# A change to a kernel

A Trainium2 kernel in Tile. Each change is traced through the code before it is run; then its result is given, and at the end why.

## The inputs

From the reference program:

~~~python
D_MODEL = 1024
BATCH = 1
SEQ = 1024
DEPTH = 1
PLE_DIM = 256
D_POOL = D_MODEL // 2
POOL_WINDOWS = (2, 4, 8, 16)
N_POOL_GROUPS = len(POOL_WINDOWS)
POOL_GROUP_DIM = D_POOL // N_POOL_GROUPS
SB_HEADS = 8
SB_HEAD_DIM = 64
D_SB = SB_HEADS * SB_HEAD_DIM
Q_BLOCK = 128
D_FF = ((8 * D_MODEL // 3 + 255) // 256) * 256
D_IN = D_POOL + 3 * D_SB + 2 * D_MODEL
RMS_EPS = 1e-6
kernel_name = "hybrid_pool_stickbreaking_gated_block"
_drawn_inputs = setup_inputs
def setup_inputs(seed: int = 0) -> dict:
    key = jax.random.key(seed)
    ks = jax.random.split(key, 20)
    f32 = jnp.float32
    def nrm(k, shape, fan_in):
        return jax.random.normal(k, shape, f32) * (fan_in ** -0.5)
    def gain(k, shape):
        return jnp.ones(shape, f32) + 0.02 * jax.random.normal(k, shape, f32)
    return {
        "x": jax.random.normal(ks[0], (BATCH, SEQ, D_MODEL), f32),
        "p": jax.random.normal(ks[1], (DEPTH, BATCH, SEQ, PLE_DIM), f32),
        "norm_mix": gain(ks[2], (DEPTH, D_MODEL)),
        "w_in": nrm(ks[3], (DEPTH, D_MODEL, D_IN), D_MODEL),
        "w_pool": nrm(ks[4], (DEPTH, N_POOL_GROUPS, POOL_GROUP_DIM, POOL_GROUP_DIM), POOL_GROUP_DIM),
        "pool_scale": gain(ks[5], (DEPTH, D_POOL)),
        "w_branch_a": nrm(ks[6], (DEPTH, D_POOL, D_MODEL), D_POOL),
        "w_branch_b": nrm(ks[7], (DEPTH, D_SB, D_MODEL), D_SB),
        "w_out": nrm(ks[8], (DEPTH, D_MODEL, D_MODEL), D_MODEL),
        "norm_ffn": gain(ks[9], (DEPTH, D_MODEL)),
        "w_ffn_gate": nrm(ks[10], (DEPTH, D_MODEL, D_FF), D_MODEL),
        "w_ffn_up": nrm(ks[11], (DEPTH, D_MODEL, D_FF), D_MODEL),
        "w_ffn_down": nrm(ks[12], (DEPTH, D_FF, D_MODEL), D_FF),
        "norm_ple": gain(ks[13], (DEPTH, D_MODEL)),
        "w_ple_gate": nrm(ks[14], (DEPTH, D_MODEL, D_MODEL), D_MODEL),
        "w_ple_proj": nrm(ks[15], (DEPTH, PLE_DIM, D_MODEL), PLE_DIM),
        "norm_final": gain(ks[16], (D_MODEL,)),
    }
def setup_inputs(seed=0):
    import zlib
    import numpy as np
    out = dict(_drawn_inputs(seed))
    spreads = {}
    factors = {'norm_mix': 4.624,
     'pool_scale': 6.54,
     'norm_ffn': 14.136,
     'norm_ple': 200.0,
     'norm_final': 23.438,
     'w_ple_gate': 23.144,
     'p': 8.0,
     'w_ple_proj': 8.0}
    for name, (base, spread) in spreads.items():
        noise = np.random.default_rng([zlib.crc32(name.encode()), seed]).standard_normal(out[name].shape)
        drawn = base * np.exp(spread * noise) if base else spread * noise
        out[name] = __import__('jax').numpy.asarray(drawn.astype(out[name].dtype))
    for name, factor in factors.items():
        out[name] = (out[name] * factor).astype(out[name].dtype)
    return out
~~~

## The kernel

This version passes the check below. Parts that the changes do not touch are left out, as marked.

~~~python
from contextlib import ExitStack
import concourse.bass as bass
import concourse.tile as tile
from concourse import mybir
from concourse.masks import make_identity
from concourse._compat import with_exitstack
F32 = mybir.dt.float32
F32R = mybir.dt.float32r
I32 = mybir.dt.int32
AF = mybir.ActivationFunctionType
ALU = mybir.AluOpType
PSUM = bass.MemoryType.PSUM
DRAM = bass.MemoryType.DRAM
P = 128
S = 1024
D = 1024
KT = D // P
DFF = 2816
FT = DFF // P
H = 8
HD = 64
EPS = 1e-6
HALF = 512
WINDOWS = (2, 4, 8, 16)
LAG = 1
AVLAG = 2
ATB = 7
NPT = 3
FILL_BIAS = 2
FILL_A = 0.8
FILL_END = 8
WARM = 8
EMB = (4, 3, 2, 2)
NEV = 8
NRAW = 6
DOWN = ("b11", "b21", "t2", "t1", "t3", "b22", "t4")
@with_exitstack
def hybrid_block(ctx, tc, xT, pT, gains, pscale, w_u, w_qk, w_v, w_ga, w_gb, w_pool, w_a, w_b,
                 w_out, w_gate, w_up, w_down, w_pg, w_pp, out):
    nc = tc.nc
    def pool(name, bufs=1, **kw):
        return tc.tile_pool(name=name, bufs=bufs, reuse_waits="tile", **kw)
    const = ctx.enter_context(pool("const"))
    dram = ctx.enter_context(tc.tile_pool(name="dram", bufs=1, space=DRAM))
    g_sb = const.tile([P, 4 * KT], F32, name="g_sb")
    nc.sync.dma_start(g_sb, gains)
    ones = const.tile([P, P], F32, name="ones")
    nc.vector.memset(ones, 1.0 / D)
    warm = const.tile([P, 1], F32, name="warm")
    nc.scalar.copy(warm, ones[:, :1])
    ident = const.tile([P, P], F32, name="ident")
    ps_sb = const.tile([P, 4], F32, name="ps_sb")
    rcnt = const.tile([P, 16], F32, name="rcnt")
    def gain(n, kt):
        return g_sb[:, n * KT + kt:n * KT + kt + 1]
    def hs(h):
        return slice(h * HALF, (h + 1) * HALF)
    def weight(src, cols):
        raw = wp.tile([P, D], F32, name="wraw")
        hi = wp.tile([P, D], F32R, name="whi")
        lo = wp.tile([P, D], F32R, name="wlo")
        nc.sync.dma_start(raw[:, :cols], src)
        for c in range(0, cols, HALF):
            cs = slice(c, c + HALF)
            split(hi[:, cs], lo[:, cs], raw[:, cs])
        return hi, lo
    def mm3(ps, w, x, first, last, onto=False):
        nc.tensor.matmul(ps, w[0], x[0], start=first, stop=False, skip_group_check=onto)
        nc.tensor.matmul(ps, w[0], x[1], start=False, stop=False, skip_group_check=onto)
        nc.tensor.matmul(ps, w[1], x[0], start=False, stop=last, skip_group_check=onto)
    def col(w, k):
        return w[0][:, k * P:(k + 1) * P], w[1][:, k * P:(k + 1) * P]
    def part(x, sl):
        return x[0][:, sl], x[1][:, sl]
    def steps(ps, w, x, sl, n=KT):
        for k in range(n):
            mm3(ps, col(w, k), part(x[k], sl), k == 0, k == n - 1)
            yield
    def project(ps, w, x, sl, n=KT):
        for _ in steps(ps, w, x, sl, n):
            pass
    def split(hi, lo, src, eng=None):
        nc.scalar.copy(hi, src)
        (eng or nc.vector).tensor_sub(lo, src, hi)
    def split_gain(hi, lo, src, g):
        nc.scalar.activation(hi, src, AF.Copy, scale=g)
        nc.vector.scalar_tensor_tensor(lo, src, g, hi, ALU.mult, ALU.subtract)
    def inv_rms(ps, acc, n, y):
        for t in range(n):
            nc.tensor.matmul(ps[:, t:t + 1], acc[:, t * P:(t + 1) * P], ones[:, :1], start=True, stop=True)
        a = const.tile([P, KT], F32, name="nrm_a", bufs=2)[:, :n]
        t = const.tile([P, KT], F32, name="nrm_t", bufs=2)[:, :n]
        nc.vector.tensor_scalar(a, ps[:, :n], EPS, None, ALU.add)
        nc.vector.tensor_scalar(y.bitcast(I32), a.bitcast(I32), -0.5, float(0x5f3759df), ALU.mult, ALU.add)
        for _ in range(3):
            nc.vector.tensor_mul(t, a, y)
            nc.vector.scalar_tensor_tensor(t, t, -0.5, y, ALU.mult, ALU.mult)
            nc.vector.scalar_tensor_tensor(y, t, 1.5, y, ALU.add, ALU.mult)
    def diagonal(diag, y, n):
        for t in range(n):
            nc.vector.tensor_scalar(diag[:, t * P:(t + 1) * P], ident, y[:, t:t + 1], float(D), ALU.mult, ALU.mult)
    def stat(psp, acc, n, diag):
        y = const.tile([P, KT], F32, name="nrm_y", bufs=2)[:, :n]
        inv_rms(psp.tile([P, HALF], F32, name="mm"), acc, n, y)
        diagonal(diag, y, n)
        return diag
    def spread(psp, diag, n):
        ps = psp.tile([P, HALF], F32, name="mm")[:, :n * P]
        nc.tensor.matmul(ps, ones, diag, start=True, stop=True)
        return ps
    def new_pair():
        return xhp.tile([P, S], F32R, name="xs"), xhp.tile([P, S], F32R, name="xs")
    def move(dst, src):
        nc.sync.dma_start(*(x.bitcast(F32) if x.dtype == F32R else x for x in (dst, src)))
    scr = lambda name, shape, dt=F32: dram.tile(shape, dt, name=name)
    d_q = [scr(f"d_q{i}", [2, P, S]) for i in range(4)]
# ... lines 117 to 120 left out
    d_g = [scr(f"d_g{i}", [P, S]) for i in range(KT)]
    d_e = [scr(f"d_e{i}", [P, S]) for i in range(KT)]
    d_o = {i: {n: scr(f"d_{n}{i}", [P, S]) for n in DOWN} for i in range(1, FT // 2 - 1)}
    d_l = [[scr(f"d_l{e}{h}", [P, S]) for h in range(2)] for e in range(2)]
    icol = const.tile([P, KT], F32, name="icol")
    ph1 = ctx.enter_context(ExitStack())
    p1c = ph1.enter_context(pool("p1c"))
    inv = p1c.tile([P, S], F32, name="inv")
# ... lines 129 to 136 left out
    u = [up.tile([P, S], F32, name=f"u{g}") for g in range(4)]
    xs = []
    wu = []
    with pool("start") as st:
        acc = st.tile([P, S], F32, name="acc")
        ps = ps8.tile([P, HALF], F32, name="mm")
        for _ in range(WARM):
            nc.tensor.matmul(ps[:, :P], ones, ones, start=True, stop=True)
        banks = [[ps8.tile([P, HALF], F32, name="mm") for _ in range(2)] for _ in range(3)]
        for k in range(KT):
            xt = st.tile([P, S], F32, name="xt", bufs=3)
            w = st.tile([P, HALF], F32, name="wraw", bufs=3)
            wh = st.tile([P, HALF], F32R, name=f"wuh{k}")
            wl = st.tile([P, HALF], F32R, name=f"wul{k}")
            pair = new_pair()
            if k == 0:
                nc.sync.dma_start(xt[:, hs(0)], xT[k][:, hs(0)])
                nc.sync.dma_start(w, w_u[k])
                nc.sync.dma_start(xt[:, hs(1)], xT[k][:, hs(1)])
                make_identity(nc, ident)
                split_gain(*part(pair, hs(0)), xt[:, hs(0)], gain(0, k))
                split(wh, wl, w)
                split_gain(*part(pair, hs(1)), xt[:, hs(1)], gain(0, k))
            else:
                nc.sync.dma_start(xt, xT[k])
                nc.sync.dma_start(w, w_u[k])
                split_gain(*pair, xt, gain(0, k))
                split(wh, wl, w)
            xs.append(pair)
            wu.append((wh, wl))
            for h in range(2):
                for m in range(3):
                    mm3(banks[m][h], col(wu[k], m), part(xs[k], hs(h)), k == 0, k == KT - 1)
            if k == 0:
                nc.scalar.activation(acc, xt, AF.Square)
            else:
                sq = st.tile([P, S], F32, name="sqx", bufs=2)
                nc.scalar.activation(sq, xt, AF.Square)
                nc.gpsimd.tensor_tensor(acc, acc, sq, ALU.add)
        nc.sync.dma_start(ps_sb, pscale)
        for c in range(1, 16):
            nc.gpsimd.memset(rcnt[:, 15 - c:16 - c], 1.0 / c)
        inv_rms(ps8.tile([P, HALF], F32, name="mm"), acc, KT, icol)
        dg = [st.tile([P, HALF], F32, name="diag", bufs=2) for _ in range(2)]
        for h in range(2):
            diagonal(dg[h], icol[:, 4 * h:4 * h + 4], 4)
        b3 = []
        for h in range(2):
            ps3 = ps8.tile([P, HALF], F32, name="mm")
            for k in range(KT):
                mm3(ps3, col(wu[k], 3), part(xs[k], hs(h)), k == 0, k == KT - 1)
                if k == 4:
                    nc.scalar.copy(inv[:, hs(h)], spread(ps8, dg[h], 4))
            b3.append(ps3)
            if h == 0:
                for m in range(3):
                    nc.vector.tensor_mul(u[m][:, hs(0)], banks[m][0], inv[:, hs(0)])
        for m in range(3):
            nc.vector.tensor_mul(u[m][:, hs(1)], banks[m][1], inv[:, hs(1)])
        for h in range(2):
            nc.vector.tensor_mul(u[3][:, hs(h)], b3[h], inv[:, hs(h)])
    def to_qk(pool, psp, i):
        dst = d_q[i] if i < 4 else d_k[i - 4]
        w = weight(w_qk[i], D)
        yield
        for h in range(2):
            ps = psp.tile([P, HALF], F32, name="mm")
            yield from steps(ps, w, xs, hs(h))
            f = tmp.tile([P, HALF], F32, name="ev")
            hi = pool.tile([P, HALF], F32R, name="evh")
            lo = pool.tile([P, HALF], F32R, name="evl")
            nc.vector.tensor_mul(f, ps, inv[:, hs(h)])
            split(hi, lo, f)
            move(dst[0, :, hs(h)], hi)
            move(dst[1, :, hs(h)], lo)
# ... lines 212 to 215 left out
    raw = abp.tile([P, 4 * P], F32, name="wpraw")
    wph = abp.tile([P, 4 * P], F32R, name="wph")
    wpl = abp.tile([P, 4 * P], F32R, name="wpl")
    nc.sync.dma_start(raw, w_pool)
    split(wph, wpl, raw)
    def pool_mix(g, w):
        cur, step = u[g], 1
        while step < w:
            nxt = abp.tile([P, S], F32, name="win", bufs=2)
# ... lines 225 to 227 left out
        po = abp.tile([P, S], F32, name="win", bufs=2)
        n = S - w + 1
        nc.vector.scalar_tensor_tensor(po[:, :n], cur[:, :n], 1.0 / w, u[g][:, :n], ALU.mult, ALU.subtract)
        nc.vector.tensor_mul(po[:, n:], cur[:, n:], rcnt[:, 16 - w:15])
        nc.vector.tensor_sub(po[:, n:], po[:, n:], u[g][:, n:])
        pl = (abp.tile([P, S], F32R, name="plh", bufs=2), abp.tile([P, S], F32R, name="pll", bufs=2))
        split(*pl, po)
        y = (yp.tile([P, S], F32R, name=f"yah{g}"), yp.tile([P, S], F32R, name=f"yal{g}"))
        for h in range(2):
            ps = ps8.tile([P, HALF], F32, name="mm")
            mm3(ps, col((wph, wpl), g), part(pl, hs(h)), True, True)
            split_gain(*part(y, hs(h)), ps, ps_sb[:, g:g + 1])
        ya.append(y)
    def run(x):
        for _ in x:
            pass
# ... lines 244 to 251 left out
    vb = [ps8.tile([P, HALF], F32, name="mm") for _ in range(KT)]
# ... lines 253 to 259 left out
    for tt in range(KT):
        vs = abp.tile([P, H, 2, HD], F32R, name="vs", bufs=2)
# ... lines 262 to 267 left out
    def gate(psp, w, h):
        ps = psp.tile([P, HALF], F32, name="mm")
        yield from steps(ps, w, xs, hs(h))
        f = tmp.tile([P, HALF], F32, name="ev")
        sg = tmp.tile([P, HALF], F32, name="sg")
        nc.vector.tensor_mul(f, ps, inv[:, hs(h)])
        nc.scalar.activation(sg, f, AF.Sigmoid)
        return sg
    def gate_a(psp, pool, m):
        w = weight(w_ga[m], D)
        yield
        for h in range(2):
            t = pool.tile([P, HALF], F32, name="ta", bufs=1)
            nc.sync.dma_start(t, d_t[m][:, hs(h)])
            sg = yield from gate(psp, w, h)
            nc.vector.tensor_mul(sg, sg, t)
            nc.sync.dma_start(d_m[m][:, hs(h)], sg)
    def gate_b(psp, m):
        w = weight(w_gb[m], D)
        yield
        for h in range(2):
            sg = yield from gate(psp, w, h)
            nc.sync.dma_start(d_g[m][:, hs(h)], sg)
# ... lines 291 to 293 left out
    def head_loads(h):
        pr, o = h // 2, (h % 2) * HD
        q = hlp.tile([P, S], F32R, name="hq")
        kh = hlp.tile([P, S], F32R, name="hkh")
        kl = hlp.tile([P, S], F32R, name="hkl")
        v = hlp.tile([P, KT, P], F32R, name="hv")
# ... lines 300 to 307 left out
    for m in range(KT):
# ... lines 309 to 311 left out
        for h in range(2):
            ps = ps8.tile([P, HALF], F32, name="mm")
            project(ps, w, ya, hs(h), 4)
            t = tmp.tile([P, HALF], F32, name=("ev", "sg")[h])
# ... lines 316 to 321 left out
    yb = [ybp.tile([P, S], F32, name=f"yb{i}") for i in range(4)]
    with att, pool("att", 2) as ap, ExitStack() as pss:
# ... lines 324 to 327 left out
        def scores(ld, qt):
# ... lines 329 to 331 left out
            z = psz.tile([P, S], F32, name="z")
# ... lines 333 to 341 left out
            b = ap.tile([P, S], F32, name="beta", bufs=LAG + 1)
            r = ap.tile([P, S], F32, name="fail")
# ... lines 344 to 351 left out
        def new_ats(nb):
            ats = [(ap.tile([P, 2, 2 * P], F32R, name="ath", bufs=ATB),
                    ap.tile([P, 2, 2 * P], F32R, name="atl", bufs=ATB)) for _ in range(nb // 2)]
            for x in ats[0]:
                nc.gpsimd.memset(x[:, 0, P:].bitcast(F32), 0.0)
            return ats
        def turn(b, qt, ats):
            e = qt % 2
            for c in range(0, KT - qt, 4):
                nblk = min(4, KT - qt - c)
                pt = pst.tile([P, 4, P], F32, name="pt")
# ... lines 363 to 372 left out
        def values(ld, j, ats, av):
            v = ld[3]
            nb = KT - 2 * j
            for bi in range(nb):
                ah, al = ats[bi // 2]
                nc.tensor.matmul(av, v[:, 2 * j + bi, :], ah[:, bi % 2, :], start=bi == 0, stop=False)
                nc.tensor.matmul(av, v[:, 2 * j + bi, :], al[:, bi % 2, :], start=False, stop=bi == nb - 1)
        def att_out(h, hh, av):
            o = (h % 2) * HD
            own, oth = slice(o, o + HD), slice(HD - o, 2 * HD - o)
            y = ap.tile([P, HALF], F32, name="yo")
            nc.scalar.copy(y[own, :], av[oth, :])
            nc.vector.tensor_add(yb[h // 2][own, hs(hh)], av[own, :], y[own, :])
        def fillers():
            for i in (2, 6, 3, 7):
                yield from to_qk(ap, psm, i)
            for m in range(KT):
                yield from gate_a(psm, ap, m)
            for m in range(KT):
                yield from gate_b(psm, m)
        fill = fillers()
        state = {"owed": 0.0, "left": 4 * 17 + 16 * 17}
        next(fill)
        def spend(x):
            state["owed"] += x
            while state["owed"] >= 1 and state["left"] > FILL_END:
                state["owed"] -= 1
                state["left"] -= 1
                next(fill, None)
        slots = [(h, qt) for h in range(H) for qt in range(KT)]
        made, avs, ats = {}, {}, {}
        rate = (state["left"] - FILL_END) / sum(KT - qt + FILL_BIAS for _, qt in slots)
        def do_turn(i):
            h, qt = slots[i]
            if qt % 2 == 0:
                ats[h, qt // 2] = new_ats(KT - qt)
            turn(made.pop(i), qt, ats[h, qt // 2])
        def do_values(i):
            h, qt = slots[i]
            if qt % 2 == 0:
                return
            j = qt // 2
            if j % 2 == 0:
                avs[h] = pso.tile([P, HALF], F32, name="av")
            values(loads[h], j, ats.pop((h, j)), avs[h][:, (j % 2) * 2 * P:(j % 2 + 1) * 2 * P])
            if j % 2 == 1:
                att_out(h, j // 2, avs[h])
        with tc.manual_schedule(engines={nc.tensor.engine}):
# ... lines 421 to 438 left out
    psp = ctx.enter_context(pool("psp", 8, space=PSUM))
    def bank():
        return psp.tile([P, HALF], F32, name="mm")
    ybsp = ph1.enter_context(pool("ybsp"))
    ybs = []
    for i, t in enumerate(yb):
        pair = ybsp.tile([P, S], F32R, name=f"ybh{i}"), ybsp.tile([P, S], F32R, name=f"ybl{i}")
# ... lines 446 to 449 left out
    def piece(src):
        raw = fp.tile([P, HALF], F32, name="wraw", bufs=NRAW)
        nc.sync.dma_start(raw, src)
        return raw
    def halves(raw):
        n = raw.shape[-1]
        pair = (fp.tile([P, HALF], F32R, name="whi", bufs=4)[:, :n], fp.tile([P, HALF], F32R, name="wlo", bufs=4)[:, :n])
        split(*pair, raw)
        return pair
    def pieces(src):
        return [halves(piece(src[:, hs(c)])) for c in range(2)]
    def whole(ps, w, x, sl):
        for k in range(KT):
            mm3(ps, col(w[k // 4], k % 4), part(x[k], sl), k == 0, k == KT - 1)
    def ev(n=HALF):
        return fp.tile([P, HALF], F32, name="ev", bufs=NEV)[:, :n]
    def pair_tile(pool):
        return pool.tile([P, S], F32R, name="t")
    def sides(t):
        return t[:, :HALF], t[:, HALF:]
    def operand(pool, n=4):
        return [sides(pair_tile(pool)) for _ in range(n)]
# ... lines 472 to 475 left out
    mg = [(mgp.tile([P, S], F32R, name=f"mgh{m}"), mgp.tile([P, S], F32R, name=f"mgl{m}")) for m in range(KT)]
    rp = ph1.enter_context(pool("rld", 3))
    for m in range(KT):
        w = weight(w_b[m], 4 * P)
        for h in range(2):
            sg = rp.tile([P, HALF], F32, name="rg")
            ma = rp.tile([P, HALF], F32, name="rm")
# ... lines 483 to 491 left out
    x2a = x2p.tile([P, KT, S], F32, name="x2")
    x2 = [x2a[:, m, :] for m in range(KT)]
# ... lines 494 to 497 left out
    acc = opp.tile([P, S], F32, name="acc")
    def square_into(acc, m, sl, eng):
        if m == 0:
            nc.scalar.activation(acc[:, sl], x2[m][:, sl], AF.Square)
        else:
            sq = ev(sl.stop - sl.start)
            nc.scalar.activation(sq, x2[m][:, sl], AF.Square)
            eng.tensor_add(acc[:, sl], acc[:, sl], sq)
    b11, b21 = operand(tap), operand(tap)
    inv_ps = []
    def normed(k, h):
        t = ev()
        nc.vector.scalar_tensor_tensor(t, x2[k][:, hs(h)], gain(1, k), inv_ps[h], ALU.mult, ALU.mult)
        return t
# ... lines 512 to 514 left out
        ps = bank()
# ... lines 516 to 522 left out
        ps = bank()
# ... lines 524 to 537 left out
    def embeds():
        for c in range(4):
            w = halves(piece(w_pp[c]))
            for e in range(2):
                for h in range(2):
                    ps = bank()
                    for k in range(2):
                        mm3(ps, col(w, 2 * e + k), pts[k][h], k == 0, k == 1)
                    o = ev()
                    nc.scalar.copy(o, ps)
                    nc.sync.dma_start(d_e[2 * c + e][:, hs(h)], o)
                    yield
    emb = embeds()
    def embed(n):
        for _ in range(n):
            next(emb, None)
    embed(EMB[0])
    dg = stat(psp, acc[:, hs(1)], 4, ev())
# ... lines 556 to 562 left out
    t3, t4 = operand(tb2), operand(tb2)
    def product(a, b, cols=range(4), ps=None):
        first = ps is None
        ps = bank() if first else ps
        for k, x in enumerate(b):
            mm3(ps, col(a, cols[k]), x, first and k == 0, k == len(b) - 1, not first)
        return ps
    def strassen(src, out):
        a11, a12, a21, a22 = (piece(src[e][:, hs(c)]) for e in range(2) for c in range(2))
        def kept(ps):
            t = ev()
            nc.scalar.copy(t, ps)
            return t
# ... lines 576 to 580 left out
        s1 = fp.tile([P, HALF], F32, name="ws")
# ... lines 582 to 585 left out
        product(halves(a11), t2, ps=x)
# ... lines 587 to 591 left out
        product(halves(a21), t3, ps=x)
        out(1, 1, x, p5)
        yield
        product(halves(a12), b22, ps=y)
        out(0, 1, y, u2)
        yield
        product(halves(a22), t4, ps=x)
# ... lines 599 to 601 left out
    def gate_out(e, h, ps, t):
        if t is None:
            t = ev()
            nc.scalar.activation(t, ps, AF.Silu)
        else:
            nc.vector.tensor_add(t, ps, t)
            nc.scalar.activation(t, t, AF.Silu)
        gated[e, h] = t
    writes = []
    def flush(n):
        for _ in range(min(n, len(writes))):
            move(*writes.pop(0))
    def up_out(ys):
        def f(e, h, ps, t):
            g = gated.pop((e, h))
            if t is None:
                nc.vector.tensor_mul(g, ps, g)
                t = g
            else:
                nc.vector.tensor_add(t, ps, t)
                nc.vector.tensor_mul(t, t, g)
            ys[e, h] = t
        return f
    def to_dram(dst, src):
        t = pair_tile(spare)
        split(*sides(t), src)
        writes.append((dst, t))
    def stage(ys, store):
# ... lines 630 to 638 left out
        nc.gpsimd.tensor_sub(ys[0, 1], ys[1, 1], ys[0, 1])
        yield
        store("t2", ys[0, 0])
        nc.gpsimd.tensor_sub(ys[1, 0], ys[1, 0], ys[0, 0])
        yield
        store("t3", ys[0, 1])
        yield
        store("t4", ys[1, 0])
        yield
    def run(x):
        for _ in x:
            pass
    embed(EMB[1])
    inv_ps.append(spread(psp, dg, 4))
    first = strassen([w_gate[0], w_gate[1]], gate_out)
    for i in range(4):
        if i == EMB[2]:
            next(first)
            next(first)
        y12, y11, y22 = normed(i, 1), normed(i, 0), normed(i + 4, 1)
        nc.vector.tensor_sub(y11, y12, y11)
        split(*t1[i], y11)
        split(*b22[i], y22)
        nc.gpsimd.tensor_sub(y11, y22, y11)
        split(*t2[i], y11)
        nc.gpsimd.tensor_sub(y12, y22, y12)
        split(*t3[i], y12)
        y21 = normed(i + 4, 0)
        nc.gpsimd.tensor_sub(y21, y21, y11)
        split(*t4[i], y21, nc.gpsimd)
        embed(EMB[3])
    embed(16)
    NF = FT // 2
    NC = FT // 4
    homes = {0: [tbp] * 6 + [spare] * 4 + [tap] * 4, 1: [tap] * 4 + [tbp] * 10,
             2: [tbp] * 2 + [spare] * 4 + [tap] * 8, 3: [tbp] * 12 + [spare] * 2, 4: [tap] * 7}
    def loading(c, o):
        home = iter(homes[c])
        for n in DOWN:
            o.setdefault(n, [])
            for i in (2 * c + 1, 2 * c + 2):
                if i < NF - 1:
                    t = pair_tile(next(home))
                    move(t, d_o[i][n])
                    o[n].append(sides(t))
                    yield
    def plain_store(ys):
        for (e, h), y in ys.items():
            to_dram(d_l[e][h], y)
            yield
    plain = [[], []]
    def plain_loading():
        for e in range(2):
            for h in range(2):
                t = pair_tile(tap)
                move(t, d_l[e][h])
                plain[e].append(sides(t))
                yield
    staging = iter(())
    op = {}
    ops = loading(0, op)
    for i in range(NF):
        g = strassen([w_gate[2 * i], w_gate[2 * i + 1]], gate_out) if i else first
        for _ in g:
            next(staging, None)
            flush(1)
        run(staging)
        flush(len(writes))
        ys = {}
        early = plain_loading()
        for n, _ in enumerate(strassen([w_up[2 * i], w_up[2 * i + 1]], up_out(ys))):
            if i == NF - 1 and n > 0:
                for _ in range(2):
                    next(early if n < 3 else ops)
        if i == 0:
            staging = plain_store(ys)
        elif i < NF - 1:
            staging = stage(ys, lambda n, y, d=d_o[i]: to_dram(d[n], y))
    tb2x.close()
    tb3x = ctx.enter_context(ExitStack())
    tb3 = tb3x.enter_context(pool("tb3"))
    wsp = tb3x.enter_context(pool("wsp", 2))
    last = {}
    def keep(n, y):
        t = tb3.tile([P, S], F32R, name=f"k{n}")
        split(*sides(t), y)
        last[n] = sides(t)
    staging = stage(ys, keep)
    units = [(c, mpp) for c in range(NC) for mpp in range(KT // 4)]
    q = HALF // 2
    class Weights:
        def __init__(self, c, mp):
            self.c, self.mp = c, mp
            self.w = [None] * 7
        def load(self, e):
            at = (4 * self.c + 2) * P
            t = piece(w_down[2 * self.mp + e][:, at:at + HALF])
            v = [t.rearrange("p (k e d) -> p e k d", e=2, d=P)[:, e] for e in range(2)]
            if e == 0:
                self.x, (self.a11, self.a12) = t, v
            else:
                self.y, (self.a21, self.a22) = t, v
        def sums(self):
            self.sx, self.s1 = ev(), ev(q)
            s2, s4 = (self.sx.rearrange("p (k e d) -> p e k d", e=2, d=P)[:, e] for e in range(2))
            s1 = self.s1.rearrange("p (k d) -> p k d", d=P)
            nc.gpsimd.tensor_add(s1, self.a21, self.a22)
            nc.gpsimd.tensor_sub(s2, s1, self.a11)
            nc.gpsimd.tensor_sub(self.a21, self.a11, self.a21)
            nc.gpsimd.tensor_sub(s4, self.a12, s2)
        def both(self, n, m, w):
            self.w[n], self.w[m] = (w, (0, 2)), (w, (1, 3))
        def w1(self):
            self.both(0, 1, halves(self.x))
        def w2(self):
            self.both(2, 5, halves(self.sx))
        def ws(self):
            pair = tuple(wsp.tile([P, q], F32R, name=n) for n in ("wsh", "wsl"))
            split(*pair, self.s1)
            self.w[3] = pair, (0, 1)
        def w3(self):
            self.both(4, 6, halves(self.y))
    def target(mp, n):
        e, h = ((0, 0), (0, 0), (0, 1), (1, 1), (1, 1), (0, 1), (1, 0))[n]
        return 2 * mp + e, h
    pair = [Weights(0, 0), Weights(0, 1)]
    for w in pair:
        for e in range(2):
            w.load(e)
    for m2 in range(KT // 2):
        raw = fp.tile([P, HALF], F32, name="wraw", bufs=NRAW)
        nc.sync.dma_start(raw.rearrange("p (m n) -> p m n", m=2),
                          w_down[2 * m2:2 * m2 + 2, :, :2 * P].rearrange("m p n -> p m n"))
        w = halves(raw)
        if m2 > 1:
            pair[m2 - 2].sums()
        for e in range(2):
            for h in range(2):
                ps = bank()
                for k in range(2):
                    mm3(ps, col(w, 2 * e + k), plain[k][h], k == 0, k == 1)
                xx = x2[2 * m2 + e][:, hs(h)]
                nc.vector.tensor_add(xx, ps, xx)
            next(staging, None)
            if m2 > 0:
                next(ops, None)
    run(staging)
    run(ops)
    for w in pair:
        w.w1()
    pair[0].w2()
    xs3 = []
    fresh = []
    def final(m, h):
        split_gain(*part(xs3[m], hs(h)), x2[m][:, hs(h)], gain(2, m))
    with tc.manual_schedule(engines={e.engine for e in (nc.tensor, nc.vector, nc.scalar, nc.gpsimd, nc.sync)}):
        waiting = None
        def evacuate():
            m, h, ps, done = waiting
            xx = x2[m][:, hs(h)]
            nc.vector.tensor_add(xx, ps, xx)
            if done:
                fresh.append((m, h))
        for u, (c, mpp) in enumerate(units):
            if mpp == 0:
                nxt = {}
                ops = loading(c + 1, nxt) if c < NC - 1 else iter(())
                if c == NC - 1:
                    tbx.close()
                    sparex.close()
                    xsp = ctx.enter_context(pool("xsp", side="right"))
                    xs3 += [(xsp.tile([P, S], F32R, name=f"xsh{m}"), xsp.tile([P, S], F32R, name=f"xsl{m}"))
                            for m in range(KT)]
            ahead = [Weights(units[u + 1][0], 2 * units[u + 1][1] + i) for i in range(2)] if u + 1 < len(units) else None
            steps = {0: [pair[1].w2], 1: [pair[0].ws], 2: [pair[1].ws], 3: [pair[0].w3], 4: [pair[1].w3]}
            if ahead:
                a, b = ahead
                loads = {0: [(a, 0), (a, 1)], 1: [(b, 0)], 6: [(b, 1)]}
                steps |= {7: [a.sums], 9: [b.sums], 11: [a.w1], 12: [b.w1], 13: [a.w2]}
            else:
                loads = {}
            banks = [{}, {}]
            for slot in range(14):
                n, i = divmod(slot, 2)
                for w, e in loads.get(slot, ()):
                    w.load(e)
                w, cols = pair[i].w[n]
                name = "xzxyxyx"[n]
                x = op[DOWN[n]] + ([last[DOWN[n]]] if c == NC - 1 else [])
                ps = banks[i][name] = product(w, x, cols, banks[i].get(name))
                if waiting:
                    evacuate()
                waiting = *target(2 * mpp + i, n), ps, c == NC - 1 and n not in (0, 2, 3)
                for step in steps.get(slot, ()):
                    step()
                if c == NC - 1 and fresh:
                    final(*fresh.pop(0))
                if mpp == 0 and slot % 2 == 1 and slot < 12 or mpp == 1 and slot % 2 == 1 or mpp == 1 and slot in (4, 8):
                    next(ops, None)
            if c < NC - 1 and mpp == 1:
                run(ops)
                op = nxt
            pair = ahead
        evacuate()
        for x in fresh:
            final(*x)
    tb3x.close()
    tapx.close()
    pp = ctx.enter_context(pool("ple"))
    acc = pp.tile([P, S], F32, name="acc")
    inv3 = pp.tile([P, S], F32, name="inv3")
    inv4 = pp.tile([P, S], F32, name="inv4")
    def ple_gate(m, w, sl):
        pe = pp.tile([P, HALF], F32, name="pe", bufs=3)[:, :sl.stop - sl.start]
        nc.sync.dma_start(pe, d_e[m][:, sl])
        pg = bank()[:, :sl.stop - sl.start]
        whole(pg, w, xs3, sl)
        return pg, pe
    def finish(m, pg, pe, sl):
        n = sl.stop - sl.start
        a = ev(n)
        nc.vector.tensor_mul(a, pg, inv3[:, sl])
        nc.scalar.activation(a, a, AF.Sigmoid)
        nc.vector.tensor_mul(a, pe, a)
        nc.vector.tensor_add(x2[m][:, sl], x2[m][:, sl], a)
        square_into(acc, m, sl, nc.vector)
    def output(sl):
        n = sl.stop - sl.start
        for c in range(0, KT, 2):
            o = pp.tile([P, 2 * HALF], F32, name="o", bufs=3)[:, :2 * n].rearrange("p (m n) -> p m n", m=2)
            for m in range(c, c + 2):
                nc.vector.scalar_tensor_tensor(o[:, m - c, :], x2[m][:, sl], gain(3, m), inv4[:, sl],
                                               ALU.mult, ALU.mult)
            nc.sync.dma_start(out[c:c + 2, :, sl].rearrange("m p n -> p m n"), o)
    def squares(h):
        for m in range(KT):
            square_into(acc, m, hs(h), nc.vector)
    def spread_into(inv, sl, dg):
        nc.scalar.copy(inv[:, sl], spread(psp, dg, (sl.stop - sl.start) // P))
    held = []
    for m in range(KT):
        w = pieces(w_pg[m])
        held.append((m, *ple_gate(m, w, hs(1))))
        if m == 0:
            squares(1)
        elif m == 1:
            dg = stat(psp, acc[:, hs(1)], 4, ev())
            squares(0)
        elif m == 2:
            spread_into(inv3, hs(1), dg)
            dg = stat(psp, acc[:, hs(0)], 4, ev())
        elif m == 3:
            spread_into(inv3, hs(0), dg)
        while m > 1 and held:
            finish(*held.pop(0), hs(1))
    def scale(m, sl):
        nc.scalar.activation(x2[m][:, sl], x2[m][:, sl], AF.Copy, scale=gain(3, m))
    def times(c, n, sl, eng, inv):
        for m in range(c, c + n):
            eng.tensor_mul(x2[m][:, sl], x2[m][:, sl], inv)
        nc.sync.dma_start(out[c:c + n, :, sl].rearrange("m p n -> p m n"), x2a[:, c:c + n, sl])
    ws = []
    for m in range(KT):
        w = pieces(w_pg[m])
        if m < KT - 2:
            finish(m, *ple_gate(m, w, hs(0)), hs(0))
            scale(m, hs(0))
        else:
            ws.append((m, w))
        if m == 0:
            dg = stat(psp, acc[:, hs(1)], 4, ev())
        if m == 1:
            spread_into(inv4, hs(1), dg)
            output(hs(1))
    q2, q3 = slice(0, 2 * P), slice(2 * P, HALF)
    for m, w in ws:
        finish(m, *ple_gate(m, w, q2), q2)
    (m, w), (m1, w1) = ws
    finish(m, *ple_gate(m, w, q3), q3)
    dg = stat(psp, acc[:, q2], 2, ev(2 * P))
    finish(m1, *ple_gate(m1, w1, q3), q3)
    nc.scalar.copy(inv4[:, q2], spread(psp, dg, 2))
    dg = stat(psp, acc[:, q3], 2, ev(2 * P))
    for m, _ in ws:
        scale(m, q2)
    for c in (0, 4):
        times(c, 4, q2, nc.gpsimd, inv4[:, q2])
    for m, _ in ws:
        scale(m, q3)
    ps = spread(psp, dg, 2)
    nc.scalar.copy(inv4[:, q3], ps)
    times(0, 2, q3, nc.gpsimd, inv4[:, q3])
    times(2, 3, q3, nc.vector, ps)
    times(5, 3, q3, nc.vector, ps)
def _cols(w):
    k, m = w.shape
    return w.reshape(k // P, P, m // P, P).transpose(2, 1, 0, 3).reshape(m // P, P, k)
def kernel(**inputs):
    import numpy as np
    import concourse.bacc as bacc
    from concourse.bass_utils import run_bass_kernel_spmd
    a = {k: np.asarray(v) for k, v in inputs.items()}
    w_in = a["w_in"][0]
    vec = lambda v: v.reshape(-1, P).T
    arrays = {
        "xT": a["x"][0, ::-1].T.reshape(KT, P, S),
        "pT": a["p"][0, 0, ::-1].T.reshape(2, P, S),
        "gains": np.concatenate([vec(a[n].reshape(-1)) for n in ("norm_mix", "norm_ffn", "norm_ple", "norm_final")], 1),
        "pscale": vec(a["pool_scale"][0]),
        "w_u": w_in[:, :512].reshape(KT, P, 512),
        "w_qk": _cols(w_in[:, 512:1536]),
        "w_v": w_in[:, 1536:2048].reshape(4, 2, P, 512).transpose(0, 2, 1, 3).reshape(4, P, D),
        "w_ga": _cols(w_in[:, 2048:3072]),
        "w_gb": _cols(w_in[:, 3072:]),
        "w_pool": a["w_pool"][0].transpose(1, 0, 2).reshape(P, 4 * P),
        "w_a": _cols(a["w_branch_a"][0]),
        "w_b": _cols(a["w_branch_b"][0]),
        "w_out": _cols(a["w_out"][0]),
        "w_gate": _cols(a["w_ffn_gate"][0]),
        "w_up": _cols(a["w_ffn_up"][0]),
        "w_down": _cols(a["w_ffn_down"][0]),
        "w_pg": _cols(a["w_ple_gate"][0]),
        "w_pp": _cols(a["w_ple_proj"][0]).reshape(4, 2, P, 2 * P).transpose(0, 2, 1, 3).reshape(4, P, 4 * P),
    }
    arrays = {f"in_{n}": np.ascontiguousarray(v) for n, v in arrays.items()}
    nc = bacc.Bacc("TRN2", target_bir_lowering=False, num_devices=1)
    args = [nc.dram_tensor(n, v.shape, mybir.dt.from_np(v.dtype), kind="ExternalInput").ap() for n, v in arrays.items()]
    args.append(nc.dram_tensor("out_0", (KT, P, S), F32, kind="ExternalOutput").ap())
    with tile.TileContext(nc) as tc:
        hybrid_block(tc, *args)
    r = run_bass_kernel_spmd(nc, [arrays], core_ids=[0])
    got = r.results[0]["out_0"]
    return np.ascontiguousarray(got.reshape(D, S).T[::-1]).reshape(1, S, D)
~~~

## The check

Each version is built for the chip and then run in the instruction-level simulator with its race detector on. The run must end, and the outputs must be finite and agree with the reference within bounds. A version can fail by a data race, a semaphore race, a deadlock, NaN or inf, wrong values, a read of memory that it has not written, or a refusal by the build. The simulator fills memory that was never written with NaN and refuses most reads of bytes that still belong to an earlier tile. Tile gives a tile its slot at its first write; tiles of one tag take their slots in the order in which the code first writes them, while other ready work may be reordered; a deadlock over slots is found when the kernel is built.

## Change 1, to the kernel above

~~~diff
--- before.py
+++ after.py
@@ -36,7 +36,7 @@
 DOWN = ("b11", "b21", "t2", "t1", "t3", "b22", "t4")
 @with_exitstack
 def hybrid_block(ctx, tc, xT, pT, gains, pscale, w_u, w_qk, w_v, w_ga, w_gb, w_pool, w_a, w_b,
-                 w_out, w_gate, w_up, w_down, w_pg, w_pp, out):
+                 w_out, w_gate, w_up, w_down, w_pg, w_pp, out, outT):
     nc = tc.nc
     def pool(name, bufs=1, **kw):
         return tc.tile_pool(name=name, bufs=bufs, reuse_waits="tile", **kw)
@@ -86,8 +86,11 @@
         nc.scalar.activation(hi, src, AF.Copy, scale=g)
         nc.vector.scalar_tensor_tensor(lo, src, g, hi, ALU.mult, ALU.subtract)
     def inv_rms(ps, acc, n, y):
+        accs = acc if isinstance(acc, list) else [acc]
         for t in range(n):
-            nc.tensor.matmul(ps[:, t:t + 1], acc[:, t * P:(t + 1) * P], ones[:, :1], start=True, stop=True)
+            for i, a in enumerate(accs):
+                nc.tensor.matmul(ps[:, t:t + 1], a[:, t * P:(t + 1) * P], ones[:, :1],
+                                 start=i == 0, stop=i == len(accs) - 1)
         a = const.tile([P, KT], F32, name="nrm_a", bufs=2)[:, :n]
         t = const.tile([P, KT], F32, name="nrm_t", bufs=2)[:, :n]
         nc.vector.tensor_scalar(a, ps[:, :n], EPS, None, ALU.add)
@@ -791,7 +794,8 @@
     fresh = []
     def final(m, h):
         split_gain(*part(xs3[m], hs(h)), x2[m][:, hs(h)], gain(2, m))
-    with tc.manual_schedule(engines={e.engine for e in (nc.tensor, nc.vector, nc.scalar, nc.gpsimd, nc.sync)}):
+    every = {e.engine for e in (nc.tensor, nc.vector, nc.scalar, nc.gpsimd, nc.sync)}
+    with tc.manual_schedule(engines=every):
         waiting = None
         def evacuate():
             m, h, ps, done = waiting
@@ -847,89 +851,183 @@
     pp = ctx.enter_context(pool("ple"))
     acc = pp.tile([P, S], F32, name="acc")
     inv3 = pp.tile([P, S], F32, name="inv3")
-    inv4 = pp.tile([P, S], F32, name="inv4")
-    def ple_gate(m, w, sl):
-        pe = pp.tile([P, HALF], F32, name="pe", bufs=3)[:, :sl.stop - sl.start]
-        nc.sync.dma_start(pe, d_e[m][:, sl])
-        pg = bank()[:, :sl.stop - sl.start]
-        whole(pg, w, xs3, sl)
-        return pg, pe
-    def finish(m, pg, pe, sl):
+    inv4 = pp.tile([P, HALF], F32, name="inv4")
+    wkp = ctx.enter_context(pool("wkp"))
+    KEEP = KT // 2
+    q2, q3 = slice(0, 2 * P), slice(2 * P, HALF)
+    kept, raws, pes = {}, {}, {}
+    def load(j):
+        m = j % KT
+        if j < KT or m < KEEP:
+            raws[j] = [piece(w_pg[m][:, hs(c)]) for c in range(2)]
+        pe = pes[j] = pp.tile([P, HALF], F32, name="pe", bufs=3)
+        nc.sync.dma_start(pe, d_e[m][:, hs(1 if j < KT else 0)])
+    w = {}
+    def prep(j, c):
+        m = j % KT
+        if j not in w:
+            w[j] = kept.get(m, [])
+        if len(w[j]) == 2:
+            return
+        raw = raws[j][c]
+        if m < KEEP:
+            pair = halves(raw)
+        else:
+            pair = [wkp.tile([P, HALF], F32R, name=f"{n}{m}{c}") for n in ("kh", "kl")]
+            split(*pair, raw)
+            kept.setdefault(m, w[j])
+        w[j].append(pair)
+    def gate_steps(ps, j, sl):
+        for k in range(KT):
+            mm3(ps, col(w[j][k // 4], k % 4), part(xs3[k], sl), k == 0, k == KT - 1)
+            yield k
+    def finish(m, ps, pe, sl, sq=None):
         n = sl.stop - sl.start
         a = ev(n)
-        nc.vector.tensor_mul(a, pg, inv3[:, sl])
+        nc.vector.tensor_mul(a, ps, inv3[:, sl])
         nc.scalar.activation(a, a, AF.Sigmoid)
+        yield
         nc.vector.tensor_mul(a, pe, a)
         nc.vector.tensor_add(x2[m][:, sl], x2[m][:, sl], a)
-        square_into(acc, m, sl, nc.vector)
-    def output(sl):
-        n = sl.stop - sl.start
-        for c in range(0, KT, 2):
-            o = pp.tile([P, 2 * HALF], F32, name="o", bufs=3)[:, :2 * n].rearrange("p (m n) -> p m n", m=2)
-            for m in range(c, c + 2):
-                nc.vector.scalar_tensor_tensor(o[:, m - c, :], x2[m][:, sl], gain(3, m), inv4[:, sl],
-                                               ALU.mult, ALU.mult)
-            nc.sync.dma_start(out[c:c + 2, :, sl].rearrange("m p n -> p m n"), o)
-    def squares(h):
-        for m in range(KT):
-            square_into(acc, m, hs(h), nc.vector)
-    def spread_into(inv, sl, dg):
-        nc.scalar.copy(inv[:, sl], spread(psp, dg, (sl.stop - sl.start) // P))
-    held = []
-    for m in range(KT):
-        w = pieces(w_pg[m])
-        held.append((m, *ple_gate(m, w, hs(1))))
-        if m == 0:
-            squares(1)
-        elif m == 1:
-            dg = stat(psp, acc[:, hs(1)], 4, ev())
-            squares(0)
-        elif m == 2:
-            spread_into(inv3, hs(1), dg)
-            dg = stat(psp, acc[:, hs(0)], 4, ev())
-        elif m == 3:
-            spread_into(inv3, hs(0), dg)
-        while m > 1 and held:
-            finish(*held.pop(0), hs(1))
-    def scale(m, sl):
-        nc.scalar.activation(x2[m][:, sl], x2[m][:, sl], AF.Copy, scale=gain(3, m))
-    def times(c, n, sl, eng, inv):
-        for m in range(c, c + n):
-            eng.tensor_mul(x2[m][:, sl], x2[m][:, sl], inv)
-        nc.sync.dma_start(out[c:c + n, :, sl].rearrange("m p n -> p m n"), x2a[:, c:c + n, sl])
-    ws = []
-    for m in range(KT):
-        w = pieces(w_pg[m])
-        if m < KT - 2:
-            finish(m, *ple_gate(m, w, hs(0)), hs(0))
-            scale(m, hs(0))
+        if sq is None:
+            sq = acc[:, sl] if m == 0 else ev(n)
+        nc.scalar.activation(sq, x2[m][:, sl], AF.Square)
+        if sl.start < HALF:
+            nc.scalar.activation(x2[m][:, sl], x2[m][:, sl], AF.Copy, scale=gain(3, m))
+        yield
+        if 0 < m and not (m == KT - 1 and sl.start < HALF):
+            nc.vector.tensor_add(acc[:, sl], acc[:, sl], sq)
+        yield
+    def do(*steps):
+        for x in steps:
+            next(x, None)
+    def squares(h, ms):
+        for m in ms:
+            if m == 0:
+                nc.scalar.activation(acc[:, hs(h)], x2[m][:, hs(h)], AF.Square)
+            else:
+                sq = ev()
+                nc.scalar.activation(sq, x2[m][:, hs(h)], AF.Square)
+                nc.vector.tensor_add(acc[:, hs(h)], acc[:, hs(h)], sq)
+    def spread_into(inv, dg):
+        nc.scalar.copy(inv, spread(psp, dg, 4))
+    def tokens(ps_of, sl, ms):
+        for t in range(sl.start // P, sl.stop // P):
+            for m in ms:
+                if (t, m // 4) not in ps_of:
+                    ps_of[t, m // 4] = bank()
+                nc.tensor.transpose(ps_of[t, m // 4][:, m % 4 * P:(m % 4 + 1) * P],
+                                    x2[m][:, t * P:(t + 1) * P], ident)
+    def tokens_out(ps_of, y, t, c, eng):
+        o = pp.tile([P, HALF], F32, name="ot", bufs=4)
+        i = t % 2
+        if eng is nc.scalar:
+            nc.scalar.activation(o, ps_of[t, c], AF.Copy, scale=y[:, i:i + 1])
         else:
-            ws.append((m, w))
-        if m == 0:
-            dg = stat(psp, acc[:, hs(1)], 4, ev())
-        if m == 1:
-            spread_into(inv4, hs(1), dg)
-            output(hs(1))
-    q2, q3 = slice(0, 2 * P), slice(2 * P, HALF)
-    for m, w in ws:
-        finish(m, *ple_gate(m, w, q2), q2)
-    (m, w), (m1, w1) = ws
-    finish(m, *ple_gate(m, w, q3), q3)
-    dg = stat(psp, acc[:, q2], 2, ev(2 * P))
-    finish(m1, *ple_gate(m1, w1, q3), q3)
-    nc.scalar.copy(inv4[:, q2], spread(psp, dg, 2))
-    dg = stat(psp, acc[:, q3], 2, ev(2 * P))
-    for m, _ in ws:
-        scale(m, q2)
-    for c in (0, 4):
-        times(c, 4, q2, nc.gpsimd, inv4[:, q2])
-    for m, _ in ws:
-        scale(m, q3)
-    ps = spread(psp, dg, 2)
-    nc.scalar.copy(inv4[:, q3], ps)
-    times(0, 2, q3, nc.gpsimd, inv4[:, q3])
-    times(2, 3, q3, nc.vector, ps)
-    times(5, 3, q3, nc.vector, ps)
+            nc.vector.tensor_scalar(o, ps_of[t, c], y[:, i:i + 1], None, ALU.mult)
+        nc.sync.dma_start(outT[t][:, hs(c)], o)
+    with tc.manual_schedule(engines=every):
+        load(0)
+        load(1)
+        for c in range(2):
+            prep(0, c)
+        load(2)
+        waits = []
+        rows = {}
+        def products(j, sl, hooks={}):
+            ps = bank()[:, :sl.stop - sl.start]
+            for k in gate_steps(ps, j, sl):
+                if k in hooks:
+                    hooks[k]()
+            return ps
+        state = {}
+        def stat_at(name, accs, n):
+            def f():
+                y = const.tile([P, KT], F32, name="nrm_y", bufs=2)[:, :n]
+                inv_rms(bank(), accs, n, y)
+                state[name] = y
+                if n == 4:
+                    dg = state[name, "dg"] = ev()
+                    diagonal(dg, y, 4)
+            return f
+        def spread_at(name, inv):
+            return lambda: spread_into(inv, state[name, "dg"])
+        def output(ms):
+            for c in ms:
+                o = pp.tile([P, 2, HALF], F32, name="o", bufs=2)
+                for m in range(c, c + 2):
+                    nc.vector.scalar_tensor_tensor(o[:, m - c, :], x2[m][:, hs(1)], gain(3, m), inv4, ALU.mult, ALU.mult)
+                nc.sync.dma_start(out[c:c + 2].rearrange("m p n -> p m n"), o)
+        hooks = {1: {4: stat_at(31, acc[:, hs(1)], 4)}, 2: {1: spread_at(31, inv3[:, hs(1)])},
+                 6: {4: stat_at(30, acc[:, hs(0)], 4)}, 7: {1: spread_at(30, inv3[:, hs(0)])},
+                 9: {3: stat_at(41, acc[:, hs(1)], 4)}, 10: {1: spread_at(41, inv4)}}
+        for j in range(14):
+            m, sl = j % KT, hs(1 if j < KT else 0)
+            if j == 1:
+                squares(1, range(1, KT))
+            ps = products(j, sl, hooks.get(j, {}))
+            if j == 0:
+                squares(1, [0])
+            todo = []
+            if j > 2:
+                todo = [waits.pop(0) for _ in range(min(len(waits), 2))]
+            f = [finish(*t) for t in todo]
+            waits.append((m, ps, pes[j], sl))
+            do(*f)
+            prep(j + 1, 0)
+            do(*f)
+            prep(j + 1, 1)
+            do(*f)
+            if 2 < j < 6:
+                squares(0, range(*((0, 3), (3, 6), (6, KT))[j - 3]))
+            if j + 3 < 2 * KT:
+                load(j + 3)
+            if j > 10 and j < 14:
+                output(((0,), (2,), (4, 6))[j - 11])
+        ps6, ps7 = {}, {}
+        sq = {}
+        def quarter(j, q, hooks={}):
+            return products(j, q, hooks)
+        def begin(m, ps, q):
+            if m == KT - 1:
+                sq[q.start] = ev(2 * P)
+            return finish(m, ps, pes[KT + m][:, q], q, sq.get(q.start) if m == KT - 1 else None)
+        f5 = [finish(*t) for t in waits]
+        prep(15, 0)
+        a2 = quarter(14, q2)
+        do(*f5)
+        do(*f5)
+        do(*f5)
+        b2 = quarter(15, q2)
+        f = begin(6, a2, q2)
+        do(f)
+        do(f)
+        do(f)
+        a3 = quarter(14, q3)
+        f = begin(7, b2, q2)
+        do(f)
+        do(f)
+        do(f)
+        b3 = quarter(15, q3, {2: stat_at(42, [acc[:, q2], sq[0]], 2)})
+        f = begin(6, a3, q3)
+        do(f)
+        do(f)
+        do(f)
+        o2, o3 = {}, {}
+        tokens(o2, q2, range(KT))
+        f = begin(7, b3, q3)
+        do(f)
+        tokens_out(o2, state[42], 0, 0, nc.scalar)
+        do(f)
+        tokens(o3, q3, range(KT - 1))
+        tokens_out(o2, state[42], 0, 1, nc.vector)
+        stat_at(43, [acc[:, q3], sq[2 * P]], 2)()
+        tokens(o3, q3, [KT - 1])
+        for c in range(2):
+            tokens_out(o2, state[42], 1, c, nc.scalar)
+        for t in (2, 3):
+            for c in range(2):
+                tokens_out(o3, state[43], t, c, (nc.vector, nc.scalar)[c])
 def _cols(w):
     k, m = w.shape
     return w.reshape(k // P, P, m // P, P).transpose(2, 1, 0, 3).reshape(m // P, P, k)
@@ -963,9 +1061,11 @@
     arrays = {f"in_{n}": np.ascontiguousarray(v) for n, v in arrays.items()}
     nc = bacc.Bacc("TRN2", target_bir_lowering=False, num_devices=1)
     args = [nc.dram_tensor(n, v.shape, mybir.dt.from_np(v.dtype), kind="ExternalInput").ap() for n, v in arrays.items()]
-    args.append(nc.dram_tensor("out_0", (KT, P, S), F32, kind="ExternalOutput").ap())
+    args.append(nc.dram_tensor("out_0", (KT, P, HALF), F32, kind="ExternalOutput").ap())
+    args.append(nc.dram_tensor("out_1", (HALF // P, P, D), F32, kind="ExternalOutput").ap())
     with tile.TileContext(nc) as tc:
         hybrid_block(tc, *args)
     r = run_bass_kernel_spmd(nc, [arrays], core_ids=[0])
-    got = r.results[0]["out_0"]
-    return np.ascontiguousarray(got.reshape(D, S).T[::-1]).reshape(1, S, D)
+    late, early = (np.asarray(r.results[0][n]) for n in ("out_1", "out_0"))
+    got = np.concatenate([late.reshape(HALF, D), early.reshape(D, HALF).T])
+    return np.ascontiguousarray(got[::-1]).reshape(1, S, D)
~~~

### Trace

1. The hunks in order.
 - The signature gains `outT`.
 - `inv_rms` accepts a list of accumulators and accumulates them into one PSUM column.
 - `every` names the five engines of the down-projection's manual schedule.
 - The tail is rewritten. `inv4` halves, pool `wkp` is new (`kh{m}{c}`, `kl{m}{c}`), and `load`, `prep`, `gate_steps`, `finish`, `tokens` and `tokens_out` are new. Tags touched include `wraw` (6), `whi`/`wlo` (4), `pe` (3), `ev` (8), `mm` (8 banks), `o` (2) and `ot` (4). All of it sits in `tc.manual_schedule(engines=every)`.
 - The host declares `out_0` as (8,128,512) and `out_1` as (4,128,1024) and joins them.

2. `inv_rms`. Does the loop name `a` clash with the later tile `a`? The tile is assigned after the loop, so no. For column t the first matmul has `start=True` and the last `stop=True`. With two accumulators the pair for column t completes before column t+1 starts. The Trainium skill's PSUM page says a first_mm clears bits over the whole bank but not data, so finished columns keep their values. Closed.

3. Space, in bytes per partition. `pp`: acc 4096, inv3 4096, inv4 2048, pe 6144, o 8192, ot 8192, which is 32768. `wkp`: 4 m × 2 c × 2 tiles × 2048 = 32768. Together 65536. The two closings just before release `tb3` (7 × 4096 = 28672), `wsp` (2 × 2 × 1024 = 4096) and `tap`, which holds at least the eight 4096-byte tiles of `b11` and `b21` (32768): 65536. The printed sizes show no net growth against the preceding phase, where `xsp`, `x2` and `fp` are equally live. No refusal shows here.

4. Host layout. Columns 512..1023 go to `out_0` feature-major; columns 0..511 go to `out_1`, where `outT[t]` rows are columns 128t+p and free index c·512+(m%4)·128+i is the feature. Concatenating late then early and reversing restores token order. Closed.

5. Weights. `load(0)`, `load(1)` and `load(2)` fill the six `wraw` slots. `prep(0, ·)` has consumed raws[0], and at trip 0 `prep(1, ·)` consumes raws[1], so `load(3)` finds raw slots. At trip 4, `prep(5,0)` makes a new list, stored by `kept.setdefault`; `prep(5,1)` finds length 1 and fills the second half. At trip 11, `prep(12,0)` finds two entries in kept[4] and returns; no raws[12] is needed. Names are written before they are read. Closed.

6. `pe` slots. Three slots. `load(0..2)` take all of them, for pe[0], pe[1] and pe[2]. The only reader of pe[j] is `nc.vector.tensor_mul(a, pe, a)`, which stands after the first `yield` in `finish`. At the end of trip 0, `if j + 3 < 2 * KT: load(j + 3)` issues `load(3)`: two raw DMAs, then `nc.sync.dma_start(pe, ...)` for a fourth `pe`. Who has read pe[0] by then? Nobody: `todo` is filled only under `if j > 2`. So this DMA must wait for finish(0), which begins at trip 3.

7. What stands behind that DMA on the sync queue? Trip 1 ends with `load(4)`: raws[4] from `w_pg[4]`, two pieces, then pe[4]. Trip 2 ends with `load(5)`. `nc.sync` is in `every`, so its order is the written one, and raws[4] is behind the blocked pe[3]. The Trainium skill's DMA page states that DMA engines do not wait on semaphores and that any wait happens on the issuing sequencer before dispatch. So a held pe[3] holds raws[4] as well.

8. Does trip 3 release pe[0] before it needs raws[4]? At j=3 `waits` holds 0, 1, 2; two are popped and `f` is finish(0), finish(1). The written order is:
 - `do(*f)`: for each, `tensor_mul(a, ps, inv3)` and the Sigmoid, stopping at the first yield, so pe is not yet read;
 - `prep(j + 1, 0)` = prep(4,0): m=4 is not below KEEP=4, so `split(*pair, raw)` runs on raws[4][0], as `nc.scalar.copy(hi, src)` and `nc.vector.tensor_sub(lo, src, hi)`;
 - the second `do(*f)`: `nc.vector.tensor_mul(a, pe, a)`, the first read of pe[0].

 The scalar copy waits for raws[4][0]. The vector subtraction waits for that copy. The pe[0] read is behind the subtraction on VectorE, whose queue the Trainium skill calls strict FIFO, and whose program order is fixed by the manual schedule. The pe[3] DMA waits for the pe[0] read, and raws[4] waits behind the pe[3] DMA. That is a closed cycle: raws[4] → pe[3] → pe[0] read → prep(4,0) → raws[4].

9. Can another slot open the cycle? pe[1] and pe[2] would serve equally, but pe[1] is read in the same second `do(*f)` and pe[2] at trip 4. Could raws[4] have come from somewhere earlier? Only `load(4)` writes it, and it is called once, at trip 1. Could the scheduler move the raw DMA ahead of pe[3]? Sync is among the manually scheduled engines, so no. Nor can the pe[0] read pass the split, since VectorE is listed too. The cycle holds on every schedule.

10. Remaining places, briefly. inv3's second half is spread at trip 2, before its first reader at trip 3. The late half's square sums run at trips 3 to 5 before the stat at trip 6. Column group 41's stat at trip 9 follows finish(7) at trip 8. In the ending, m=7 leaves its square in `sq[q.start]`, and the list form of `inv_rms` adds it. The transposes fill four banks for o2 and four for o3, and two o2 banks are evacuated before stat 43 asks for one. None of these gives an earlier fault.

11. Weighing. Values, layout and printed space hold up. The cycle over the three `pe` slots is certain, because every edge is a printed line inside a region whose five engines keep written order. Since slots are handed out while the kernel is built, the cycle should be found there, as a deadlock at the fourth `pe`, before any output exists. The forecast is a deadlock.

Verdict before the run: it deadlocks (chance of passing: 4 in 100).

### Result

The version deadlocked.

~~~text
DeadlockException: Deadlock detected!
Tile pe_12371 (needed by I-12372, InstDMACopy from kernel.py::864) is waiting for a slot of tag 'pe' (without tag= or offset=, a tile's tag is its name) of pool 'ple' (bufs=3); all of that tag's slots are held by pe_12311, pe_12317, pe_12331.
If the tiles on a line above must be live at the same time, raise bufs= for their tag or give some of them another tag.
  line 1066, in kernel: with tile.TileContext(nc) as tc:
~~~

## Trying a fix

Step 8 found this cycle. `pe_12371`, needed by I-12372, is likely pe[3]; the holders `pe_12311`, `pe_12317` and `pe_12331` are likely pe[0] to pe[2], filling `bufs=3`. The change's guard `if j > 2` delays their first reads; admitting trip 2 frees two and needs no space.

~~~diff
--- before.py
+++ after.py
@@ -970,5 +970,5 @@
                 squares(1, [0])
             todo = []
-            if j > 2:
+            if j > 1:
                 todo = [waits.pop(0) for _ in range(min(len(waits), 2))]
             f = [finish(*t) for t in todo]
~~~

Trip 2 now reads pe[0] and pe[1] after `prep(3, 0)`, whose raws[3] precedes pe[3] on the sync queue. pe[3] and pe[4] then get slots before trip 3 needs raws[4]; later trips retire one entry each. inv3's half is spread at k=1 of trip 2, before these reads, and stat 31 reads acc in trip 1. Space is unchanged. A hidden fault in the ending remains the main risk. Chance of passing: 88 in 100.

The patched version passed the check.

The run confirms that with the finishes of trip 2 admitted three `pe` slots suffice, and no second fault shows in the ending; the patched version was not run on a chip. It cures the fault with prefetch, `bufs=3` and manual order kept. What it gives up is slack in trips 2 to 4: finish(0), finish(1) and finish(2) each come one trip earlier, the first two just behind the spread of `inv3`; finish(3) stays at trip 4. The run does not show the individual edges of the cycle.

## Why change 1 failed

When all slots of a tag are held, the next tile's first write waits until one of them has been released, and in a manual schedule everything written after that write on the same queue waits too. The first half is stated with the check and borne out by the message; the second comes from `engines=every`.

In the earlier kernel `pe` also had `bufs=3`, but `while m > 1 and held` read every held tile by trip 2, before the fourth load was written, and outside a manual schedule.

On a chip. The build stops while the instructions are being ordered, so no program exists and nothing reaches a chip.

The trace in hindsight. Steps 6 to 9 decided it and hold: the fourth `pe`, its first release at trip 3, and raws[4] behind it. Step 1 slips in calling `finish` new, since the earlier kernel had a `finish` that this change rewrites as a generator. The recounts agree: 32768 bytes for `pp`, 32768 for `wkp`, 28672 + 4096 + 32768 for the released pools, four banks each for `o2` and `o3`. The message confirms the blocked DMA and its three holders; it does not print the rest of the cycle, which rests on the code. The space comparison of step 3 leans partly on pool lines left out, but the patched version keeps those sizes and passed. Its pass also bears out the values, the layout and the ending that steps 4, 5 and 10 read through.

To carry over. When loads are issued ahead under a manual schedule, count the tiles of each tag requested before the first one's last read. If they are more than its slots, check that the read does not stand behind work fed by a DMA that is written after the waiting one on the same queue.
